# Two-layer pooling, LRU and attention block with a top-4 expert MLP

A Trainium2 kernel in raw Bass, and a series of changes to it. Each change is traced through the code, then its result is given.

Each engine runs its own `Fori` loop over two layers, and semaphores wrapped in `Counter` carry all ordering between them: `at(l, k)` asks for the k-th count of layer `l` on a semaphore that is never reset. The sync engine streams parameters and a four-slot ring of expert weights. The tensor engine transposes and multiplies into eight PSUM banks, which the scalar and vector engines read out. The Pool engine computes inverse roots, the pooling sums and part of the GELU. A mixing stage adds to `x`, after which a router picks four of 32 experts per token and `add_expert` accumulates their gated outputs into `x`.

## The inputs

The reference program's inputs, by name, type and shape:

~~~text
x: float32 [1, 256, 1024]
norm1_g: float32 [2, 1024]
w_in: float32 [2, 1024, 2304]
pool_w: float32 [2, 4, 64, 64]
pool_scale: float32 [2, 256]
conv_w: float32 [2, 4, 256]
conv_b: float32 [2, 256]
lru_wa: float32 [2, 4, 64, 64]
lru_ba: float32 [2, 256]
lru_wx: float32 [2, 4, 64, 64]
lru_bx: float32 [2, 256]
lru_lambda: float32 [2, 256]
q_norm_g: float32 [2, 64]
k_norm_g: float32 [2, 64]
out_norm_g: float32 [2, 1024]
w_out: float32 [2, 1024, 1024]
norm2_g: float32 [2, 1024]
router_w: float32 [2, 1024, 32]
router_b: float32 [2, 32]
w_gate_up: float32 [2, 32, 1024, 512]
b_gate_up: float32 [2, 32, 512]
w_down: float32 [2, 32, 256, 1024]
b_down: float32 [2, 32, 1024]
~~~

## The kernel

This version passes the check below. Parts that the changes do not touch are left out, as marked.

~~~python
from contextlib import ExitStack
import concourse.bass as bass
from concourse import mybir
P = 128
F32 = mybir.dt.float32
U32 = mybir.dt.uint32
ALU = mybir.AluOpType
ACT = mybir.ActivationFunctionType
AX = mybir.AxisListType
DEPTH, SEQ, D = 2, 256, 1024
TT = SEQ // P
KD = D // P
IN_W = 2304
HEADS, DH = 8, 64
ATT = HEADS * DH
E, FF, TOPK = 32, 256, 4
CONV = 4
PAD = 16
KEYS = P + 2 * P
EPS = 1e-6
LIMIT, ALPHA = 7.0, 1.702
GU = KD * 2 * FF
DN = (FF // P) * D
SLOT = GU + DN
RING = 4
G1, OG, PS, CW, CB, BA, BX, LAM, BD, QG, KG = 0, 8, 16, 18, 26, 28, 30, 32, 34, 802, 866
NA = 930
G2, RW, BGU, RB = 0, 8, 264, 392
NB = 393
ATANH_TERMS = 9
class Counter:
    def __init__(self, sem, per):
        self.sem, self.per = sem, per
    def at(self, layer, k):
        return self.sem, layer * self.per + k
def build(nc, x_in, small_a, small_b, w_in, w_out, experts, b_down, consts, out):
    with ExitStack() as ctx:
        def sb(name, *shape, dt=F32):
            return ctx.enter_context(nc.sbuf_tensor(name, [P, *shape], dt))
        def counter(name, per):
            return Counter(ctx.enter_context(nc.semaphore(name)), per)
        bank = [ctx.enter_context(nc.psum_tensor(f"bank{i}", [P, 512], F32)) for i in range(8)]
        x = sb("x", TT, D)
        ring = sb("ring", RING, SLOT)
        wout = sb("wout", KD, D)
        cst = sb("cst", consts.shape[1])
        pa = sb("pa", NA)
        pb = sb("pb", NB)
        xn = sb("xn", TT, D)
        ysq = xn[:, :, :].rearrange("p t d -> p (t d)").rearrange("p (k s) -> p k s", k=KD)
        hT = sb("hT", KD, SEQ)
        yT = hT
        ms = sb("ms", 8)
        rstd = sb("rstd", 8)
        vt = sb("vt", TT, ATT)
        tmp = sb("tmp", ATT)
# ... lines 57 to 78 left out
        def two(ap):
            return ap.rearrange("p (c s) -> p c s", c=2)
        th_r, th_i, la, tn = (two(rot[:, n, t, :]) for n in range(2) for t in range(TT))
        ea = th_r
# ... lines 83 to 98 left out
        def by_parity(ap):
            return ap.rearrange("p c s -> p (c s)").rearrange("p (q f s) -> p q f s", q=2, f=2)
        g, u = by_parity(qkT[:, 0, :, :]), by_parity(qkT[:, 1, :, :])
        th, act_t = by_parity(rot[:, 0, :, :]), by_parity(rot[:, 1, :, :])
# ... lines 103 to 111 left out
        passed = counter("waits_passed", 0)
        once, zeroed = counter("once_landed", 0), counter("pads_zeroed", 0)
        pa_in, pb_in = counter("params_a_landed", 16), counter("params_b_landed", 16)
        bdn_in = counter("b_down_landed", 16)
        win_in = [counter(f"w_in_{n}_landed", 16) for n in range(4)]
        wout_in = counter("w_out_landed", 16)
        slot_in = [counter(f"expert_slot{j}_landed", 16 * (E // RING)) for j in range(RING)]
        ms_ok = counter("squares_summed", 4)
        rstd_ok = counter("rstd_ready", 4)
        rstd_mid = counter("rstd_half", 4)
        xn_ok = counter("tokens_normalised", 4)
        tr_ok = counter("h_transposed", 8)
        hT_act, hT_dve = counter("hT_by_act", 8), counter("hT_by_dve", 8)
        proj_ok = counter("projected", 9)
        proj_free = counter("projection_copied", 5)
        sq_ok = counter("qk_squared", 4)
        hsum_ok = counter("qk_head_sums", 4)
        hr_mid, hr_ok = counter("qk_rstd_half", 4), counter("qk_rstd_ready", 4)
        rope = counter("rope_steps", 24)
        qkT_ps, qkT_ok = counter("qk_transposed", 4), counter("qkT_ready", 4)
        sp_dve, sp_act = counter("softplus_steps", 19), counter("softplus_exp", 1)
        conv_ok = counter("conv_steps", 8)
        lru_ps = counter("lru_gates_product", 2)
        lru_a = counter("lru_activations", 7)
        lru_d = counter("lru_steps", 14)
        gelu_p, gelu_a = counter("gelu_steps", 5), counter("gelu_tanh", 1)
        pool_p, pool_ps, pool_ok = counter("pool_steps", 9), counter("pool_product", 1), counter("pool_out", 2)
        ysq_pl, ysq_at = counter("y_squares", 4), counter("attention_squares", 4)
        st_ps, st_ok = counter("group_sums", 2), counter("group_sums_copied", 2)
        gr_mid, gr_ok = counter("group_rstd_half", 2), counter("group_rstd_ready", 2)
        s_ps, s_ok, e_ok = counter("scores", 8), counter("scores_masked", 16), counter("exp_done", 16)
        rd_ok, pn_ok = counter("den_reciprocal", 8), counter("probs_normalised", 8)
        pt_ps, pt_ok = counter("probs_transposed", 8), counter("probsT_copied", 8)
        o_ps, o_ok = counter("attention_out", 4), counter("attention_yT", 4)
        wo_ps, wo_ok = counter("w_out_product", 12), counter("w_out_added", 12)
        lgT_ps, lgT_ok = counter("logitsT", 1), counter("logitsT_copied", 1)
        lg_ps, rt = counter("logits", 1), counter("router_steps", 40)
        rt_act = counter("router_exp", 2)
        gT_ps, gT_ok = counter("gates_transposed", 1), counter("gatesT_copied", 1)
        gu_ps = counter("gate_up_product", E)
        gu_rd = counter("gate_up_read", E)
        sg_ok, am_ok, act_ok = counter("tanh_done", E), counter("swiglu_half", E), counter("swiglu_done", E)
        gclip = counter("gate_up_clipped", 2 * E)
        y_ps, y_ok = counter("down_product", 2 * (E + 1)), counter("down_added", 4 * (E + 1))
        stored = counter("out_stored", 0)
        def alone(eng, sem, value):
            eng.wait_ge(sem, value)
            eng.sem_inc(passed.sem, 1)
        block = ctx.enter_context(nc.Block())
        WIN_COLS = [(768, 1280), (1280, 1792), (0, 768), (1792, 2304)]
        @block.sync
        def _(sp_):
            sp_.dma_start(x[:, :, :], x_in).then_inc(once.sem, 16)
            sp_.dma_start(cst[:, :], consts).then_inc(once.sem, 16)
            with sp_.Fori(0, DEPTH) as l:
                sp_.wait_ge(*y_ps.at(l, 0))
                sp_.dma_start(pa[:, :], small_a[bass.ds(l, 1)].rearrange("o p c -> (o p) c")).then_inc(pa_in.sem, 16)
                for n, (a, b) in enumerate(WIN_COLS):
                    sp_.dma_start(win[:, :, a:b], w_in[bass.ds(l, 1), :, :, a:b].rearrange("o p k c -> (o p) k c")
                                  ).then_inc(win_in[n].sem, 16)
                sp_.wait_ge(*y_ok.at(l, 0))
                sp_.dma_start(pb[:, :], small_b[bass.ds(l, 1)].rearrange("o p c -> (o p) c")).then_inc(pb_in.sem, 16)
                sp_.dma_start(wout[:, :, :], w_out[bass.ds(l, 1)].rearrange("o p k c -> (o p) k c")
                              ).then_inc(wout_in.sem, 16)
                for j in (3, 0, 1, 2):
                    if j == 0:
                        sp_.wait_ge(*proj_ok.at(l, 9))
                    sp_.dma_start(ring[:, j, :], experts[bass.ds(l * E + j, 1)].rearrange("o p c -> (o p) c")
                                  ).then_inc(slot_in[j].sem, 16)
                sp_.wait_ge(*o_ps.at(l, 4))
                sp_.dma_start(bdn[0:E, :], b_down[bass.ds(l, 1)].rearrange("o e d -> (o e) d")).then_inc(bdn_in.sem, 16)
                with sp_.Fori(1, E // RING) as i:
                    for j in range(RING):
                        sp_.wait_ge(*y_ps.at(l, 2 * (RING * i + j - RING + 2)))
                        sp_.dma_start(ring[:, j, :], experts[bass.ds(l * E + RING * i + j, 1)].rearrange("o p c -> (o p) c")
                                      ).then_inc(slot_in[j].sem, 16)
            sp_.wait_ge(*y_ok.at(DEPTH, 0))
            sp_.dma_start(out, x[:, :, :]).then_inc(stored.sem, 16)
            sp_.wait_ge(stored.sem, 16)
        @block.tensor
        def _(pe):
            pe.wait_ge(once.sem, 32)
            with pe.Fori(0, DEPTH) as l:
                def transpose_tokens(c):
                    pe.wait_ge(*xn_ok.at(l, 2 * c + 2))
                    for b in range(4):
                        for dt in range(2):
                            for t in range(TT):
                                k = 2 * b + dt
                                mm = pe.transpose(bank[b][:, dt * SEQ + t * P:dt * SEQ + t * P + P],
                                                  xn[:, t, k * P:k * P + P], ident)
                        mm.then_inc(tr_ok.sem, 1)
                pe.wait_ge(*gu_rd.at(l, 0))
                transpose_tokens(0)
                pe.wait_ge(*y_ok.at(l, 0))
                pe.wait_ge(*hT_act.at(l, 4))
                pe.wait_ge(*hT_dve.at(l, 4))
# ... lines 209 to 229 left out
                def project_v(t):
                    for k in range(KD):
                        mm = pe.matmul(bank[3][:, :], hT[:, k, t * P:t * P + P], win[:, k, 1792:2304],
                                       start=(k == 0), stop=(k == KD - 1))
                    mm.then_inc(proj_ok.sem, 1)
# ... lines 235 to 243 left out
                project_v(1)
                pe.wait_ge(*pool_p.at(l, 9))
                pe.wait_ge(*proj_free.at(l, 3))
                for c in range(2):
                    mm = pe.matmul(bank[2][:, c * SEQ:c * SEQ + SEQ], pa[:, BD + (4 + c) * P:BD + (5 + c) * P],
                                   pooled[:, c, :], start=True, stop=True)
                mm.then_inc(pool_ps.sem, 1)
                def scores(h):
                    if h == 0:
                        pe.wait_ge(*qkT_ok.at(l, 4))
                    if h >= 2:
                        pe.wait_ge(*s_ok.at(l, 2 * h - 2))
                    s, r = bank[4 + h % 2], slice(DH * (h % 2), DH * (h % 2) + DH)
                    pe.matmul(s[:, 0:P], qkT[r, 0, h // 2, 0:P], qkT[r, 1, h // 2, 0:P], start=True, stop=True)
                    pe.matmul(s[:, P:KEYS], qkT[r, 0, h // 2, P:SEQ], qkT[r, 1, h // 2, :], start=True,
                              stop=True).then_inc(s_ps.sem, 1)
                def turn_probs(h):
                    pe.wait_ge(*pn_ok.at(l, h + 1))
                    if h == 0:
                        pe.wait_ge(*qkT_ok.at(l, 4))
                    if h >= 2:
                        pe.wait_ge(*pt_ok.at(l, h - 1))
                    for c in range(3):
                        mm = pe.transpose(bank[6 + h % 2][:, c * P:c * P + P], prob[:, h % 2, c * P:c * P + P], ident)
                    mm.then_inc(pt_ps.sem, 1)
                def values(h):
# ... lines 270 to 274 left out
                    if h == 2:
                        pe.wait_ge(*lru_a.at(l, 4))
                    if h >= 4 and h % 2 == 0:
                        pe.wait_ge(*o_ok.at(l, pr - 1))
                    o = bank[pr % 2][DH * (h % 2):DH * (h % 2) + DH, :]
# ... lines 280 to 285 left out
                def group_sums(b, groups):
                    for n, (k0, k1) in enumerate(groups):
                        for t in range(TT):
                            c = SEQ + 2 * n + t
                            for k in range(k0, k1):
                                mm = pe.matmul(bank[b][:, c:c + 1], ysq[:, k, t * P:t * P + P], ones,
                                               start=(k == k0), stop=(k == k1 - 1))
                    mm.then_inc(st_ps.sem, 1)
                def out_unit(n, k0, k1):
                    t, c = (n // 2) % 2, n % 2
                    if n == 0:
                        pe.wait_ge(*wout_in.at(l, 16))
                        pe.wait_ge(*pool_ok.at(l, 2))
                    if n == 1:
                        pe.wait_ge(*proj_free.at(l, 5))
# ... lines 301 to 338 left out
                def gate_up(e, j, parity, first):
                    if first:
                        pe.wait_ge(*slot_in[j].at(l, 16))
                    else:
                        pe.wait_ge(*slot_in[j].at(l, (e - j) * (16 // RING) + 16))
                        pe.wait_ge(*gu_rd.at(l, e - 1))
                    for c in range(4):
                        for k in range(KD):
                            mm = pe.matmul(bank[2 * parity + c // 2][:, (c % 2) * SEQ:(c % 2) * SEQ + SEQ],
                                           ring[:, j, k * 2 * FF + c * P:k * 2 * FF + c * P + P], hT[:, k, :],
                                           start=(k == 0), stop=(k == KD - 1))
                    mm.then_inc(gu_ps.sem, 1)
                def down(e, j):
                    pe.wait_ge(*act_ok.at(l, e + 1))
                    for t in range(TT):
                        for c in range(2):
                            pe.wait_ge(*y_ok.at(l, 4 * e + 2 * t + c + 1))
                            for k in range(2):
                                mm = pe.matmul(bank[4 + 2 * t + c][:, :], act_t[:, j % 2, k, t * P:t * P + P],
                                               ring[:, j, GU + k * D + c * 512:GU + k * D + c * 512 + 512],
                                               start=(k == 0), stop=(k == 1))
                        mm.then_inc(y_ps.sem, 1)
                pe.wait_ge(*tr_ok.at(l, 8))
                gate_up(0, 0, 0, True)
                alone(pe, *lgT_ok.at(l, 1))
                for t in range(TT):
                    mm = pe.transpose(bank[5][:, t * E:t * E + E], lgT[0:E, t * P:t * P + P], ident[0:E, 0:E])
                mm.then_inc(lg_ps.sem, 1)
                gate_up(1, 1, 1, True)
                alone(pe, *rt.at(l, 40))
                for t in range(TT):
                    mm = pe.transpose(bank[6][0:E, t * P:t * P + P], gates[:, t, :], ident)
                mm.then_inc(gT_ps.sem, 1)
                pe.wait_ge(*gT_ok.at(l, 1))
                pe.wait_ge(*bdn_in.at(l, 16))
                for t in range(TT):
                    for c in range(2):
                        mm = pe.matmul(bank[4 + 2 * t + c][:, :], gT[0:E, t * P:t * P + P], bdn[0:E, c * 512:c * 512 + 512],
                                       start=True, stop=True)
                    mm.then_inc(y_ps.sem, 1)
                down(0, 0)
                gate_up(2, 2, 0, False)
                down(1, 1)
                gate_up(3, 3, 1, False)
                with pe.Fori(0, E // RING - 1) as i:
                    for j in range(RING):
                        down(RING * i + 2 + j, (2 + j) % RING)
                        gate_up(RING * i + RING + j, j, j % 2, False)
                for e in (E - 2, E - 1):
                    down(e, e % RING)
        @block.vector
        def _(dve):
            dve.memset(up[:, :, 0:CONV - 1], 0.0)
            dve.memset(pp[:, :, 0:PAD], 0.0).then_inc(zeroed.sem, 1)
            dve.wait_ge(once.sem, 32)
            dve.wait_ge(zeroed.sem, 1)
            with dve.Fori(0, DEPTH) as l:
                def normalise(c):
                    for t in range(TT):
                        dve.wait_ge(*rstd_ok.at(l, 2 * c + t + 1))
                        dve.tensor_scalar(xn[:, t, :], x[:, t, :], rstd[:, 2 * c + t:2 * c + t + 1], None, ALU.mult
                                          ).then_inc(xn_ok.sem, 1)
                def turned(c, gain):
                    for b in (1, 3):
                        dve.wait_ge(*tr_ok.at(l, 4 * c + b + 1))
                        for dt in range(2):
                            k = 2 * b + dt
                            dve.tensor_scalar(hT[:, k, :], bank[b][:, dt * SEQ:dt * SEQ + SEQ], gain[:, k:k + 1], None,
                                              ALU.mult).then_inc(hT_dve.sem, 1)
# ... lines 408 to 411 left out
                def tiny(ins):
                    ins.then_inc(sp_dve.sem, 1)
                    steps[0] += 1
                    dve.wait_ge(*sp_dve.at(l, steps[0]))
                lam = pa[:, LAM:LAM + 2]
                tiny(dve.tensor_scalar(sp[:, 0, :], lam, -1.0, None, ALU.mult))
                tiny(dve.tensor_tensor(sp[:, 1, :], lam, sp[:, 0, :], ALU.max))
                tiny(dve.tensor_scalar(hb[:, :], pa[:, BA:BA + 4], 0.5, None, ALU.mult))
                dve.wait_ge(*sp_act.at(l, 1))
                tiny(dve.tensor_scalar(sp[:, 3, :], sp[:, 2, :], 2.0, None, ALU.add))
                tiny(dve.reciprocal(sp[:, 4, :], sp[:, 3, :]))
# ... lines 423 to 488 left out
                dve.scalar_tensor_tensor(tn[:, :, :], tn[:, :, :], 2.0, rec[:, :, :], ALU.mult, ALU.mult
                                         ).then_inc(lru_d.sem, 1)
                dve.wait_ge(*pool_ps.at(l, 1))
                for c in range(2):
                    dve.tensor_scalar(pooled[:, c, :], bank[2][:, c * SEQ:c * SEQ + SEQ], pa[:, PS + c:PS + c + 1], None,
                                      ALU.mult).then_inc(pool_ok.sem, 1)
                dve.wait_ge(*pool_ok.at(l, 2))
                for c in range(2):
                    dve.tensor_scalar(yT[:, c, :], pooled[:, c, :], pa[:, OG + c:OG + c + 1], None, ALU.mult
# ... lines 498 to 500 left out
                dve.wait_ge(*lru_d.at(l, 9))
                dve.scalar_tensor_tensor(th_i[:, :, :], th_i[:, :, :], 0.5, tn[:, :, :], ALU.mult, ALU.mult
                                         ).then_inc(lru_d.sem, 1)
                dve.wait_ge(*lru_d.at(l, 10))
                for c in range(2):
                    ins = dve.tensor_tensor_scan(la[:, c, :], ea[:, c, :], th_i[:, c, :], 0.0, ALU.mult, ALU.add)
                ins.then_inc(lru_d.sem, 1)
                dve.wait_ge(*lru_d.at(l, 11))
                dve.wait_ge(*gelu_p.at(l, 5))
                dve.tensor_tensor(xc[:, :, :], la[:, :, :], gl[:, :, :], ALU.mult).then_inc(lru_d.sem, 1)
                dve.wait_ge(*lru_d.at(l, 12))
                for c in range(2):
                    dve.tensor_scalar(yT[:, 2 + c, :], xc[:, c, :], pa[:, OG + 2 + c:OG + 3 + c], None, ALU.mult
                                      ).then_inc(lru_d.sem, 1)
                def masked(h):
                    for t, (a, b) in enumerate(((0, P), (P, KEYS))):
                        if h >= 2 and t == 0:
                            dve.wait_ge(*pt_ps.at(l, h - 1))
                        if t == 0:
                            alone(dve, *s_ps.at(l, h + 1))
                        dve.tensor_tensor_reduce(prob[:, h % 2, a:b], bank[4 + h % 2][:, a:b], mask[:, a:b], -1.0, 3e38,
                                                 ALU.add, ALU.min, nmax[:, 2 * h + t:2 * h + t + 1]).then_inc(s_ok.sem, 1)
                def normalised(h):
                    dve.wait_ge(*e_ok.at(l, 2 * h + 2))
                    dve.reciprocal(rden[:, 2 * h:2 * h + 2], den[:, 2 * h:2 * h + 2]).then_inc(rd_ok.sem, 1)
                    dve.wait_ge(*rd_ok.at(l, h + 1))
                    for t, (a, b) in enumerate(((0, P), (P, KEYS))):
                        ins = dve.tensor_scalar(prob[:, h % 2, a:b], prob[:, h % 2, a:b], rden[:, 2 * h + t:2 * h + t + 1],
                                                None, ALU.mult)
                    ins.then_inc(pn_ok.sem, 1)
                def attention_y(pr):
                    dve.wait_ge(*ysq_at.at(l, pr + 1))
                    dve.tensor_scalar(yT[:, 4 + pr, :], bank[pr % 2][:, 0:SEQ], pa[:, OG + 4 + pr:OG + 5 + pr], None,
                                      ALU.mult).then_inc(o_ok.sem, 1)
                def added(n, grp):
                    t, c = (n // 2) % 2, n % 2
                    dve.wait_ge(*wo_ps.at(l, n + 1))
                    if n >= 4:
                        dve.wait_ge(*wo_ok.at(l, n - 3))
                    xs = x[:, t, c * 512:c * 512 + 512]
                    dve.scalar_tensor_tensor(xs, bank[2 + n % 2][:, :], grs[:, 2 * grp + t:2 * grp + t + 1], xs,
                                             ALU.mult, ALU.add).then_inc(wo_ok.sem, 1)
                for h in range(HEADS + 2):
# ... lines 544 to 548 left out
                    if 1 <= h < HEADS + 1:
                        normalised(h - 1)
                    if h >= 3 and h % 2:
                        attention_y((h - 3) // 2)
                    if h == 2:
# ... lines 554 to 559 left out
                for n in range(8, 12):
                    added(n, 2)
                normalise(1)
                dve.wait_ge(*pb_in.at(l, 16))
                turned(1, pb[:, G2:G2 + KD])
                dve.wait_ge(*lgT_ps.at(l, 1))
                dve.tensor_scalar(lgT[0:E, :], bank[4][0:E, 0:SEQ], pb[0:E, RB:RB + 1], None, ALU.add).then_inc(lgT_ok.sem, 1)
                rs = [0]
                def step(ins):
                    ins.then_inc(rt.sem, 1)
                    rs[0] += 1
                def settle():
                    dve.wait_ge(*rt.at(l, rs[0]))
                dve.wait_ge(*lg_ps.at(l, 1))
                step(dve.tensor_copy(lg[:, :, :], bank[5][:, 0:TT * E].rearrange("p (t e) -> p t e", t=TT)))
                alone(dve, *rt.at(l, 1))
                for t in range(TT):
                    step(dve.max(top[:, t, :], lg[:, t, :]))
                alone(dve, *rt.at(l, 3))
                for t in range(TT):
                    step(dve.max_index(tix[:, t, :], top[:, t, :], lg[:, t, :]))
                    step(dve.tensor_scalar(ntop[:, t:t + 1], top[:, t, 0:1], -1.0, None, ALU.mult))
                settle()
                step(dve.tensor_copy(tif[:, :, :], tix[:, :, :]))
                dve.wait_ge(*rt_act.at(l, 2))
                step(dve.reciprocal(rp4[:, :], psum4[:, :]))
                settle()
                for t in range(TT):
                    step(dve.tensor_scalar(ptop[:, t, :], ptop[:, t, :], rp4[:, t:t + 1], None, ALU.mult))
                settle()
                for t in range(TT):
                    for k in range(TOPK):
                        step(dve.tensor_scalar(hot[:, t, k, :], iota_e, tif[:, t, k:k + 1], ptop[:, t, k:k + 1],
                                               ALU.is_equal, ALU.mult))
                settle()
                step(dve.tensor_tensor(hot[:, :, 0:2, :], hot[:, :, 0:2, :], hot[:, :, 2:4, :], ALU.add))
                settle()
                step(dve.tensor_tensor(gates[:, :, :], hot[:, :, 0, :], hot[:, :, 1, :], ALU.add))
                ins = dve.wait_ge(*rt.at(l, rs[0]))
                dve.sem_inc(rt.sem, 40 - rs[0])
                def swiglu_in(e, q):
                    dve.wait_ge(*gu_ps.at(l, e + 1))
                    for f in range(2):
                        dve.tensor_scalar(g[:, q, f, :], bank[2 * q][:, f * SEQ:f * SEQ + SEQ],
                                          pb[:, bass.ds(BGU + e * 4 + f, 1)], LIMIT, ALU.add, ALU.min)
                    for f in range(2):
                        ins = dve.tensor_scalar(u[:, q, f, :], bank[2 * q + 1][:, f * SEQ:f * SEQ + SEQ],
                                                pb[:, bass.ds(BGU + e * 4 + 2 + f, 1)], LIMIT, ALU.add, ALU.min)
                    ins.then_inc(gu_rd.sem, 1)
                    dve.wait_ge(*gu_rd.at(l, e + 1))
                    dve.tensor_scalar(u[:, q, :, :], u[:, q, :, :], -LIMIT, 1.0, ALU.max, ALU.add).then_inc(gclip.sem, 1)
                def swiglu_out(e, q):
                    dve.wait_ge(*sg_ok.at(l, e + 1))
                    dve.scalar_tensor_tensor(th[:, q, :, :], th[:, q, :, :], 1.0, g[:, q, :, :], ALU.add, ALU.mult
                                             ).then_inc(gclip.sem, 1)
                    dve.wait_ge(*gclip.at(l, 2 * e + 2))
                    dve.wait_ge(*y_ps.at(l, 2 * e))
                    dve.scalar_tensor_tensor(act_t[:, q, :, :], th[:, q, :, :], 0.5, u[:, q, :, :], ALU.mult, ALU.mult
                                             ).then_inc(act_ok.sem, 1)
                def add_bias():
                    for t in range(TT):
                        dve.wait_ge(*y_ps.at(l, t + 1))
                        for c in range(2):
                            xs = x[:, t, c * 512:c * 512 + 512]
                            dve.tensor_tensor(xs, bank[4 + 2 * t + c][:, :], xs, ALU.add).then_inc(y_ok.sem, 1)
                def add_expert(e):
                    for t in range(TT):
                        dve.wait_ge(*y_ps.at(l, 2 * (e + 1) + t + 1))
                        for c in range(2):
                            dve.wait_ge(*y_ok.at(l, 4 * e + 2 * t + c + 1))
                            xs = x[:, t, c * 512:c * 512 + 512]
                            dve.scalar_tensor_tensor(xs, bank[4 + 2 * t + c][:, :], gates[:, t, bass.ds(e, 1)], xs,
                                                     ALU.mult, ALU.add).then_inc(y_ok.sem, 1)
                swiglu_in(0, 0)
                dve.wait_ge(*gT_ps.at(l, 1))
                dve.tensor_copy(gT[0:E, :], bank[6][0:E, 0:SEQ]).then_inc(gT_ok.sem, 1)
                swiglu_out(0, 0)
                add_bias()
                swiglu_in(1, 1)
                swiglu_out(1, 1)
                with dve.Fori(0, (E - 2) // 2) as i:
                    for q in range(2):
                        add_expert(2 * i + q)
                        swiglu_in(2 * i + 2 + q, q)
                        swiglu_out(2 * i + 2 + q, q)
                add_expert(E - 2)
                add_expert(E - 1)
        @block.scalar
        def _(act):
            act.wait_ge(once.sem, 32)
            with act.Fori(0, DEPTH) as l:
                def squares(c):
                    for t in range(TT):
                        act.activation(xn[:, t, :], x[:, t, :], ACT.Square, accum_out=ms[:, 2 * c + t:2 * c + t + 1]
                                       ).then_inc(ms_ok.sem, 1)
                def turned(c, gain):
                    for b in (0, 2):
                        act.wait_ge(*tr_ok.at(l, 4 * c + b + 1))
                        for dt in range(2):
                            k = 2 * b + dt
                            act.activation(hT[:, k, :], bank[b][:, dt * SEQ:dt * SEQ + SEQ], ACT.Copy,
                                           scale=gain[:, k:k + 1]).then_inc(hT_act.sem, 1)
                act.wait_ge(*y_ok.at(l, 0))
                squares(0)
                act.wait_ge(*pa_in.at(l, 16))
                turned(0, pa[:, G1:G1 + KD])
                act.wait_ge(*sp_dve.at(l, 2))
                act.activation(sp[:, 2, :], sp[:, 1, :], ACT.Exp, scale=-1.0).then_inc(sp_act.sem, 1)
                for w in range(4):
                    act.wait_ge(*proj_ok.at(l, w + 1))
# ... lines 670 to 681 left out
                for b, dst in enumerate((th_r, th_i)):
                    act.wait_ge(*lru_ps.at(l, b + 1))
                    if b == 0:
                        act.wait_ge(*sp_dve.at(l, 3))
                    for c in range(2):
                        act.activation(dst[:, c, :], bank[b][:, c * SEQ:c * SEQ + SEQ], ACT.Tanh,
# ... lines 688 to 697 left out
                for h in range(HEADS + 2):
# ... lines 699 to 704 left out
                    if 1 <= h < HEADS + 1:
                        act.wait_ge(*pt_ps.at(l, h))
                        act.copy(probT[:, (h - 1) % 2, :], bank[6 + (h - 1) % 2][:, 0:KEYS]).then_inc(pt_ok.sem, 1)
                    if h >= 3 and h % 2:
                        pr = (h - 3) // 2
                        act.wait_ge(*o_ps.at(l, pr + 1))
# ... lines 711 to 714 left out
                turned(1, pb[:, G2:G2 + KD])
                act.wait_ge(*rt.at(l, 7))
                for t in range(TT):
                    act.activation(ptop[:, t, :], top[:, t, 0:TOPK], ACT.Exp, bias=ntop[:, t:t + 1],
                                   accum_out=psum4[:, t:t + 1]).then_inc(rt_act.sem, 1)
                with act.Fori(0, E // 2) as i:
                    for q in range(2):
                        e = 2 * i + q
                        act.wait_ge(*gu_rd.at(l, e + 1))
                        act.wait_ge(*act_ok.at(l, 2 * i))
                        act.activation(th[:, q, :, :], g[:, q, :, :], ACT.Tanh, scale=0.5 * ALPHA).then_inc(sg_ok.sem, 1)
        @block.gpsimd
        def _(pool):
            pool.wait_ge(once.sem, 32)
            pool.wait_ge(zeroed.sem, 1)
            with pool.Fori(0, DEPTH) as l:
                def inverse_roots(dst, src, n, scale, after, mid, ok, k):
                    alone(pool, *after)
                    pool.tensor_scalar(dst, src, scale, EPS, ALU.mult, ALU.add).then_inc(mid.sem, 1)
                    pool.wait_ge(*mid.at(l, k))
                    pool.tensor_tensor(dst, dst, half[:, 0:n], ALU.pow).then_inc(ok.sem, 1)
                def token_roots(c):
                    for t in range(TT):
                        a = 2 * c + t
                        inverse_roots(rstd[:, a:a + 1], ms[:, a:a + 1], 1, 1.0 / D, ms_ok.at(l, a + 1), rstd_mid, rstd_ok, a + 1)
                token_roots(0)
                for w in range(4):
                    inverse_roots(hs[:, w, 8:16], hs[:, w, 0:8], 8, 1.0 / DH, hsum_ok.at(l, w + 1), hr_mid, hr_ok, w + 1)
                pool.wait_ge(*proj_free.at(l, 2))
                pool.tensor_tensor(gl[:, :, :], gt[:, :, :], gt[:, :, :], ALU.mult).then_inc(gelu_p.sem, 1)
                alone(pool, *gelu_p.at(l, 1))
                pool.tensor_scalar(gl[:, :, :], gl[:, :, :], 0.044715, 1.0, ALU.mult, ALU.add).then_inc(gelu_p.sem, 1)
                pool.wait_ge(*gelu_p.at(l, 2))
                pool.tensor_tensor(gl[:, :, :], gl[:, :, :], gt[:, :, :], ALU.mult).then_inc(gelu_p.sem, 1)
                pool.wait_ge(*proj_free.at(l, 3))
                N = PAD + SEQ
                steps = [0]
                def turn(out_, in0, in1, op):
                    pool.tensor_tensor(out_, in0, in1, op).then_inc(pool_p.sem, 1)
                    steps[0] += 1
                    pool.wait_ge(*pool_p.at(l, steps[0]))
                turn(p2[:, :, 1:N], pp[:, :, 1:N], pp[:, :, 0:N - 1], ALU.add)
                turn(p4[:, :, 3:N], p2[:, :, 3:N], p2[:, :, 1:N - 2], ALU.add)
                pool.wait_ge(*rope.at(l, 24))
                turn(pooled[0:64, 0, :], p2[0:64, 0, PAD:], invc[0:64, 0, :], ALU.mult)
                turn(pooled[64:P, 0, :], p4[64:P, 0, PAD:], invc[64:P, 0, :], ALU.mult)
                turn(p2[:, 1, 7:N], p4[:, 1, 7:N], p4[:, 1, 3:N - 4], ALU.add)
                turn(pooled[0:64, 1, :], p2[0:64, 1, PAD:], invc[0:64, 1, :], ALU.mult)
                turn(p4[64:P, 1, PAD:N], p2[64:P, 1, PAD:N], p2[64:P, 1, PAD - 8:N - 8], ALU.add)
                turn(pooled[64:P, 1, :], p4[64:P, 1, PAD:], invc[64:P, 1, :], ALU.mult)
                turn(pooled[:, :, :], pooled[:, :, :], pp[:, :, PAD:], ALU.subtract)
                alone(pool, *gelu_a.at(l, 1))
                pool.tensor_scalar(gl[:, :, :], gl[:, :, :], 0.5, 0.5, ALU.mult, ALU.add).then_inc(gelu_p.sem, 1)
                pool.wait_ge(*gelu_p.at(l, 4))
                pool.tensor_tensor(gl[:, :, :], gl[:, :, :], gt[:, :, :], ALU.mult).then_inc(gelu_p.sem, 1)
                pool.wait_ge(*pool_ok.at(l, 2))
                pool.tensor_tensor(ysq[:, 0:2, :], pooled[:, :, :], pooled[:, :, :], ALU.mult).then_inc(ysq_pl.sem, 2)
                pool.wait_ge(*lru_d.at(l, 12))
                pool.tensor_tensor(ysq[:, 2:4, :], xc[:, :, :], xc[:, :, :], ALU.mult).then_inc(ysq_pl.sem, 2)
                inverse_roots(grs[:, 0:4], gstat[:, 0:4], 4, 1.0 / 256, st_ok.at(l, 1), gr_mid, gr_ok, 1)
                inverse_roots(grs[:, 4:6], gstat[:, 4:6], 2, 1.0 / ATT, st_ok.at(l, 2), gr_mid, gr_ok, 2)
                token_roots(1)
def kernel(x, norm1_g, w_in, pool_w, pool_scale, conv_w, conv_b, lru_wa, lru_ba, lru_wx, lru_bx, lru_lambda,
# ... lines 778 to 781 left out
    A = np.asarray
    def columns(a, n):
        a = A(a).reshape(DEPTH, -1, n, P)
        return a.transpose(0, 3, 1, 2).reshape(DEPTH, P, -1)
    def block_diagonal(w):
        m = np.zeros((DEPTH, P, 2, P), np.float32)
        for b in range(4):
            r = slice(64 * (b % 2), 64 * (b % 2) + 64)
            m[:, r, b // 2, r] = A(w)[:, b]
        return m.reshape(DEPTH, P, 2 * P)
    def spread(a):
        return np.broadcast_to(A(a)[:, None, :], (DEPTH, P, a.shape[-1]))
    small_a = np.concatenate([
        columns(norm1_g, 8), columns(out_norm_g, 8), columns(pool_scale, 2), columns(conv_w, 2), columns(conv_b, 2),
# ... lines 796 to 812 left out
    def by_token(a):
        return a.reshape(TT, P, -1).transpose(1, 0, 2).reshape(P, -1)
    dist = np.arange(SEQ)[:, None] - np.arange(SEQ)[None, :]
    seen = (dist >= 0) * ((dist <= 128).astype(np.float64) + (dist % 4 == 0) + (dist % 16 == 0))
# ... lines 817 to 829 left out
    args = [nc.dram_tensor(k, v.shape, mybir.dt.from_np(v.dtype), kind="ExternalInput").ap() for k, v in arrays.items()]
    out = nc.dram_tensor("out", (P, TT, D), F32, kind="ExternalOutput").ap()
# ... lines 832 to 835 left out
~~~

## The check

Each version is built for the chip and then run in the instruction-level simulator with its race detector on. The run must end, and the outputs must be finite and agree with the reference within bounds. A version can fail by a data race (a PSUM bank conflict among them), a semaphore race, a deadlock, NaN or inf, wrong values, a read of memory that it has not written, or a refusal by the build. The simulator fills memory that was never written with NaN and refuses most reads of bytes that still belong to an earlier tile.

## Change 1, to the kernel above

~~~diff
--- before.py
+++ after.py
@@ -129,13 +129,13 @@
         hr_mid, hr_ok = counter("qk_rstd_half", 4), counter("qk_rstd_ready", 4)
         rope = counter("rope_steps", 24)
         qkT_ps, qkT_ok = counter("qk_transposed", 4), counter("qkT_ready", 4)
-        sp_dve, sp_act = counter("softplus_steps", 19), counter("softplus_exp", 1)
+        sp_dve, sp_act = counter("softplus_steps", 20), counter("softplus_exp", 1)
         conv_ok = counter("conv_steps", 8)
         lru_ps = counter("lru_gates_product", 2)
         lru_a = counter("lru_activations", 7)
         lru_d = counter("lru_steps", 14)
         gelu_p, gelu_a = counter("gelu_steps", 5), counter("gelu_tanh", 1)
-        pool_p, pool_ps, pool_ok = counter("pool_steps", 9), counter("pool_product", 1), counter("pool_out", 2)
+        pool_p, pool_ps, pool_ok = counter("pool_steps", 10), counter("pool_product", 1), counter("pool_out", 2)
         ysq_pl, ysq_at = counter("y_squares", 4), counter("attention_squares", 4)
         st_ps, st_ok = counter("group_sums", 2), counter("group_sums_copied", 2)
         gr_mid, gr_ok = counter("group_rstd_half", 2), counter("group_rstd_ready", 2)
~~~

The change raises the per-layer stride of `sp_dve` from 19 to 20 and that of `pool_p` from 9 to 10, leaving the code that increments and waits on them alone. Two things are to be checked: whether `turn` and its neighbours raise `pool_p` by exactly 10 in each layer, and whether `tiny` and the other softplus steps raise `sp_dve` by exactly 20 in each layer.

The calls of `turn` write `p2`, `p4`, two halves of `pooled[..., 0, :]`, `p2[:, 1, 7:N]`, half of `pooled[..., 1, :]`, `p4[64:P, 1, PAD:N]`, the other half, and the subtraction. That is nine, and no other printed line raises `pool_p`. In layer 1 the first `turn` would make the count 10 and wait for 1*10 + 1 = 11, so this place is broken too.

Each `tiny` adds 1 to `sp_dve` and waits for `at(l, steps[0])`. At stride 19, layer 1's first `tiny` waits for 20 straight after its own increment, so layer 0 leaves at least 19. With 20 or more left, `act.wait_ge(*sp_dve.at(l, 2))` would pass before `sp[:, 1, :]` was rewritten, a race. The total is therefore 19.

At stride 20, layer 1's first `tiny` makes 19 + 1 = 20 and waits for 21. The next increment stands behind that wait on the same queue. The vector engine therefore stops there for good, whether or not `turn` has been reached, and the scalar engine stops at `sp_dve.at(l, 2)`, which asks for 22.

Verdict: it deadlocks.

Result: the version deadlocked.

~~~text
DeadlockException: Deadlock detected!
simulate(): machine quiescent with 15 timeline(s) still parked — deadlock:
  Core 0: DVE waits for an instruction of its own.
  The program has branches, so an instruction said to be still to come may never run.
  Core 0: DVE is stuck at I-1256 (TensorTensor, kernel.py:418): softplus_steps (Sem131) is 20 and must be >= 21. DVE I-1250 (TensorScalarPtr, kernel.py:417) adds 1 on each pass of its loop, and DVE is stuck in that loop at I-1256; 18 more instructions would add to it.
  Core 0: SP is stuck at I-2471 (FusedRegOps, just before kernel.py:179): projected (Sem122) is 16 and must be >= 18. PE I-264 (Matmult, kernel.py:213) adds 1 on each pass of its loop, and PE is stuck in that loop at I-344; 8 more instructions would add to it.
  Core 0: PL is stuck at I-2319 (Eve
~~~

## Change 2, to the kernel above

~~~diff
--- before.py
+++ after.py
@@ -365,7 +365,7 @@
                     mm = pe.transpose(bank[5][:, t * E:t * E + E], lgT[0:E, t * P:t * P + P], ident[0:E, 0:E])
                 mm.then_inc(lg_ps.sem, 1)
                 gate_up(1, 1, 1, True)
-                alone(pe, *rt.at(l, 40))
+                pe.wait_ge(*rt.at(l, 40))
                 for t in range(TT):
                     mm = pe.transpose(bank[6][0:E, t * P:t * P + P], gates[:, t, :], ident)
                 mm.then_inc(gT_ps.sem, 1)
@@ -513,11 +513,10 @@
                     dve.tensor_scalar(yT[:, 2 + c, :], xc[:, c, :], pa[:, OG + 2 + c:OG + 3 + c], None, ALU.mult
                                       ).then_inc(lru_d.sem, 1)
                 def masked(h):
+                    dve.wait_ge(*s_ps.at(l, h + 1))
                     for t, (a, b) in enumerate(((0, P), (P, KEYS))):
-                        if h >= 2 and t == 0:
+                        if h >= 2:
                             dve.wait_ge(*pt_ps.at(l, h - 1))
-                        if t == 0:
-                            alone(dve, *s_ps.at(l, h + 1))
                         dve.tensor_tensor_reduce(prob[:, h % 2, a:b], bank[4 + h % 2][:, a:b], mask[:, a:b], -1.0, 3e38,
                                                  ALU.add, ALU.min, nmax[:, 2 * h + t:2 * h + t + 1]).then_inc(s_ok.sem, 1)
                 def normalised(h):
~~~

The change turns the `alone` waits before the `gates` transposes and in `masked` into plain waits, takes `s_ps` first in `masked`, and waits on `pt_ps` before both reductions. Two things are to be checked: whether each `tensor_tensor_reduce` follows both the scores it reads and the transposes of the `prob` half it overwrites, and whether the transposes into `bank[6]` follow the finished `gates`.

`scores(h)` writes `bank[4 + h % 2]` and raises `s_ps` once, on its second matmul. `masked(h)` now opens with `s_ps.at(l, h + 1)`, ahead of both reductions. The half `prob[:, h % 2, ...]` was last read by `turn_probs(h - 2)`, whose final transpose gives `pt_ps` its count h - 1, the value asked for when `h >= 2`. The wait at `t == 1` repeats a value already met.

For h of 0 and 1 in layer 1, the older transposes belong to layer 0. The Trainium skill's page "PSUM — Partial Sum Buffer" states that matmuls complete in program order, so the new `s_ps` count follows them. Swapping the two waits leaves the same pair in front of the first reduction, so no new circle arises.

The step that writes `gates` is the router's 21st. The vector engine waits for `rt.at(l, 21)`, then adds 40 - 21 = 19. The plain wait still asks for 40, which includes that addition. The dropped increments went to `passed.sem`, on which no printed line waits.

Verdict: it passes the check.

Result: the version passed the check.

## Change 3, to the kernel above

~~~diff
--- before.py
+++ after.py
@@ -29,16 +29,16 @@
 NB = 393
 ATANH_TERMS = 9
 class Counter:
-    def __init__(self, sem, per):
-        self.sem, self.per = sem, per
+    def __init__(self, sem, per, base=0):
+        self.sem, self.per, self.base = sem, per, base
     def at(self, layer, k):
-        return self.sem, layer * self.per + k
+        return self.sem, layer * self.per + k + self.base
 def build(nc, x_in, small_a, small_b, w_in, w_out, experts, b_down, consts, out):
     with ExitStack() as ctx:
         def sb(name, *shape, dt=F32):
             return ctx.enter_context(nc.sbuf_tensor(name, [P, *shape], dt))
-        def counter(name, per):
-            return Counter(ctx.enter_context(nc.semaphore(name)), per)
+        def counter(name, per, base=0):
+            return Counter(ctx.enter_context(nc.semaphore(name)), per, base)
         bank = [ctx.enter_context(nc.psum_tensor(f"bank{i}", [P, 512], F32)) for i in range(8)]
         x = sb("x", TT, D)
         ring = sb("ring", RING, SLOT)
@@ -149,10 +149,10 @@
         rt_act = counter("router_exp", 2)
         gT_ps, gT_ok = counter("gates_transposed", 1), counter("gatesT_copied", 1)
         gu_ps = counter("gate_up_product", E)
-        gu_rd = counter("gate_up_read", E)
-        sg_ok, am_ok, act_ok = counter("tanh_done", E), counter("swiglu_half", E), counter("swiglu_done", E)
+        gu_rd = counter("gate_up_read", E, base=1)
+        sg_ok, am_ok, act_ok = counter("tanh_done", E), counter("swiglu_half", E), counter("swiglu_done", E, base=1)
         gclip = counter("gate_up_clipped", 2 * E)
-        y_ps, y_ok = counter("down_product", 2 * (E + 1)), counter("down_added", 4 * (E + 1))
+        y_ps, y_ok = counter("down_product", 2 * (E + 1), base=1), counter("down_added", 4 * (E + 1), base=1)
         stored = counter("out_stored", 0)
         def alone(eng, sem, value):
             eng.wait_ge(sem, value)
@@ -190,6 +190,7 @@
             sp_.wait_ge(stored.sem, 16)
         @block.tensor
         def _(pe):
+            pe.sem_inc(y_ps.sem, 1)
             pe.wait_ge(once.sem, 32)
             with pe.Fori(0, DEPTH) as l:
                 def transpose_tokens(c):
@@ -388,6 +389,8 @@
                     down(e, e % RING)
         @block.vector
         def _(dve):
+            for c in (gu_rd, act_ok, y_ok):
+                dve.sem_inc(c.sem, 1)
             dve.memset(up[:, :, 0:CONV - 1], 0.0)
             dve.memset(pp[:, :, 0:PAD], 0.0).then_inc(zeroed.sem, 1)
             dve.wait_ge(once.sem, 32)
~~~

The change gives `gu_rd`, `act_ok`, `y_ps` and `y_ok` a base of 1, added in `at`, and has the tensor and vector engines increment them once at the start. Two things are to be checked: whether every wait on these four semaphores includes the base exactly once, and whether each starting increment is issued before any wait that could depend on it.

Every printed wait on `gu_rd`, `act_ok`, `y_ps` and `y_ok` takes its value from `at`, which adds `base` once, outside `layer * self.per`. Per layer, `swiglu_in` raises `gu_rd` 32 times and `swiglu_out` raises `act_ok` 32 times. The bias products and 32 calls of `down` raise `y_ps` by 2 + 64 = 66. `add_bias` and `add_expert` raise `y_ok` by 4 + 128 = 132. These equal the strides, so after l layers each count is l strides plus 1. The closing `y_ok.at(DEPTH, 0)` asks for 265, which is 264 + 1.

`pe.sem_inc(y_ps.sem, 1)` is the tensor engine's first line, and the three vector increments stand before that engine's memsets and waits. All four are outside `Fori`, so each happens once and hangs on nothing. They satisfy the opening waits for `at(0, 0)` = 1 on the sync, tensor and scalar engines. In the printed code `y_ps` is raised by the tensor engine alone and the other three by the vector engine alone, with the base first, so count 1 + k still marks step k.

Verdict: it passes the check.

Result: the version passed the check.
